# A change to a kernel

A Trainium2 kernel in Tile. Each change is traced through the code before it is run; then its result is given, and at the end why.

## The inputs

From the reference program:

~~~python
D_MODEL = 1024
BATCH = 1
SEQ = 256
DEPTH = 1
HEAD_DIM = 64
RWKV_HEADS = 8
RWKV_WIDTH = RWKV_HEADS * HEAD_DIM
ATT_HEADS = 8
ATT_WIDTH = ATT_HEADS * HEAD_DIM
IDX_HEADS = 8
IDX_DIM = 64
DECAY_RANK = 64
AAA_RANK = 64
GATE_RANK = 128
MAX_TOPK = 256
Q_BLOCK = 128
ROPE_THETA = 10000.0
D_FF = ((8 * D_MODEL // 3 + 255) // 256) * 256
NORM_EPS = 1e-6
LNX_EPS = 64e-5
RWKV_COLS = 3 * RWKV_WIDTH + DECAY_RANK + AAA_RANK + GATE_RANK
ATT_COLS = 3 * ATT_WIDTH
IDX_COLS = IDX_HEADS * IDX_DIM + IDX_DIM + IDX_HEADS
GATE_COLS = 2 * D_MODEL
IN_COLS = RWKV_COLS + ATT_COLS + IDX_COLS + GATE_COLS
GDN_HEADS = 8
GDN_DK = 128
GDN_DV = 128
GDN_CONV = 4
GDN_CHUNK = 64
DIL_PATTERN = ((128, 1), (512, 4), (2048, 16))
DIL_HEADS_PER_GROUP = 4
DIL_HD = 128
DIL_BLOCK = 128
N_EXPERTS = 64
TOP_K = 8
N_GROUPS = 8
TOPK_GROUPS = 4
D_EXPERT = 256
D_SHARED = 256
ROUTE_SCALE = 2.5
MOE_TOKEN_BLOCK = 512
EPS = 1e-6
GDN_QK_W = GDN_HEADS * GDN_DK
GDN_V_W = GDN_HEADS * GDN_DV
def setup_inputs(seed=0):
    out = dict(first_inputs(seed))
    for name, value in second_inputs(seed + 1).items():
        if name != "x":
            out[name + "_2"] = value
    return out
def setup_inputs(seed=0):
    import zlib
    import numpy as np
    out = dict(_drawn_inputs(seed))
    spreads = {}
    factors = {'k_k': 4.288,
     'lnx_b': 3.96,
     'g_mix_2': 2.706,
     'gdn_norm_g_2': 3.918,
     'dil_q_norm_g_2': 5.75,
     'dil_k_norm_g_2': 4.901}
    for name, (base, spread) in spreads.items():
        noise = np.random.default_rng([zlib.crc32(name.encode()), seed]).standard_normal(out[name].shape)
        drawn = base * np.exp(spread * noise) if base else spread * noise
        out[name] = __import__('jax').numpy.asarray(drawn.astype(out[name].dtype))
    for name, factor in factors.items():
        out[name] = (out[name] * factor).astype(out[name].dtype)
    return out
~~~

## The kernel

This version passes the check below. Parts that the changes do not touch are left out, as marked.

~~~python
from contextlib import ExitStack
import numpy as np
import concourse.bass as bass
import concourse.tile as tile
from concourse import mybir
F32 = mybir.dt.float32
F32R = mybir.dt.float32r
AF = mybir.ActivationFunctionType
ALU = mybir.AluOpType
AX = mybir.AxisListType
PSUM = bass.MemoryType.PSUM
D = 1024
S = 256
NB = D // 128
NEG = -1.0e30
MARK = -3.3e38
NW = 3
NR2 = 20
NSTAT = 4
NA = 12
KAPPA = float(np.exp(-0.5))
class Cols:
    def __init__(self):
        self.parts, self.at, self.n = [], {}, 0
    def add(self, name, a):
        a = np.asarray(a)
        if a.shape[0] < 128:
            a = np.concatenate([a, np.zeros((128 - a.shape[0],) + a.shape[1:], a.dtype)], 0)
        a = a.reshape(128, -1)
        self.at[name] = (self.n, a.shape[1])
        self.parts.append(a)
        self.n += a.shape[1]
    def array(self):
        return np.ascontiguousarray(np.concatenate(self.parts, 1))
def constants():
# ... lines 36 to 41 left out
    lev = []
# ... lines 43 to 46 left out
    c.add("cos", np.tile(np.cos(ang), (4, 1)).astype(f))
    c.add("sin", np.tile(np.concatenate([-np.sin(ang), np.sin(ang)], 0), (2, 1)).astype(f))
# ... lines 49 to 87 left out
    m.add("ltie", np.tile((np.arange(64)[None, :] < np.arange(64)[:, None]).astype(f), (2, 1)))
    m.add("iota", np.tile(np.arange(128, dtype=f), (128, 1)))
    add = np.zeros(64, f)
    add[:NSTAT] = 1.0e6 * (NSTAT - np.arange(NSTAT))
    m.add("keyrow", np.tile(add, (128, 1)))
    m.add("keycol", np.tile(add, 2)[:, None])
    m.add("ecol", np.where(p < 64, p, 0).astype(f)[:, None])
    m.add("cap", np.tile(np.where(np.arange(64) < NA, 128, 64).astype(f), (128, 1)))
    return c0, c, d, m
def fcols(v):
    v = np.asarray(v)
    return np.ascontiguousarray(v.reshape(-1, 128).T)
def wgroups(w, cols):
    k, n = w.shape
    return np.ascontiguousarray(
        w.reshape(k // 128, 128, n // cols, cols).transpose(2, 1, 0, 3).reshape(n // cols, 128, -1))
def lay_out(inp):
    A = {}
    P = Cols()
    x = np.asarray(inp["x"]).reshape(S, D)
    A["xT"] = np.ascontiguousarray(x.T.reshape(NB, 128, S).transpose(1, 0, 2).reshape(128, -1))
    w_in = np.asarray(inp["w_in"])
    rw, at, ix = 1792, 1792 + 1536, 1792 + 1536 + 584
    A["w_in"] = wgroups(np.concatenate([w_in[:, :at + 512], w_in[:, ix:]], 1), 256)
# ... lines 112 to 151 left out
    return A, P.at, cat
def body(tc, A, pat, cat, taps=None, upto=99):
    with ExitStack() as es:
        _body(es, tc, A, pat, cat, taps or {}, upto)
def _body(es, tc, A, pat, cat, taps, upto):
    nc = tc.nc
    pool = lambda name, bufs=1: es.enter_context(tc.tile_pool(name=name, bufs=bufs))
    cp = pool("const")
    wp = pool("wts")
    ap_ = pool("act")
    ps = es.enter_context(tc.tile_pool(name="ps", bufs=1, space=PSUM))
    xT = ap_.tile([128, NB, S], F32, name="hT", tag="s0", bufs=1)
    nc.sync.dma_start(out=xT.rearrange("p a b -> p (a b)"), in_=A["xT"])
    par = cp.tile(list(A["params"].shape), F32, name="par")
    nc.scalar.dma_start(out=par, in_=A["params"])
    cst = {}
    def load_consts(pool_, i):
        cst[i] = pool_.tile(list(A["consts%d" % i].shape), F32, name="cst%d" % i)
        nc.scalar.dma_start(out=cst[i], in_=A["consts%d" % i])
    load_consts(cp, 0)
    ones = cp.tile([128, 128], F32, name="ones")
    nc.vector.memset(ones, 1.0)
    def pcol(name, j=0, n=1):
        o = pat[name][0] + j
        return par[:, o:o + n]
    def cc(name, rows=128):
        i, o, n = cat[name]
        return cst[i][0:rows, o:o + n]
    ident = cc("ident")
    epsd = cp.tile([128, 4], F32, name="epsd")
    for i, v in enumerate((1e-6, 64e-5)):
        nc.vector.memset(epsd[:, i:i + 1], v)
    def tap(name, t):
        if name in taps:
            nc.sync.dma_start(out=taps[name], in_=t)
    def pt(tag, name, bufs):
        return ps.tile([128, 512], F32, name=name, tag=tag, bufs=bufs)
    def wload(src):
        n = src.shape[-1]
        t = wp.tile([128, 2048], F32, name="w", tag="w", bufs=NW)
        nc.sync.dma_start(out=t[:, :n], in_=src)
        return t[:, :n]
    def wsplit(w):
        out = []
        for o in range(0, w.shape[-1], 1024):
            x = w[:, o:min(o + 1024, w.shape[-1])]
            n = x.shape[-1]
            hi = wp.tile([128, 1024], F32R, name="wh", tag="wh", bufs=3)
            lo = wp.tile([128, 1024], F32R, name="wl", tag="wl", bufs=3)
            nc.scalar.copy(hi[:, :n], x)
            nc.vector.tensor_sub(lo[:, :n], x, hi[:, :n].bitcast(F32))
            out.append((hi[:, :n], lo[:, :n]))
        return out
    def wblocks(src, cols):
        for hi, lo in wsplit(wload(src)):
            for o in range(0, hi.shape[-1], cols):
                yield hi[:, o:o + cols], lo[:, o:o + cols]
    def mm3(out, lhs, rhs, first, last):
        (lh, ll), (rh, rl) = lhs, rhs
        kw = dict(skip_group_check=True)
        nc.tensor.matmul(out, lh, rh, start=first, stop=False, **kw)
        nc.tensor.matmul(out, lh, rl, start=False, stop=False, **kw)
        nc.tensor.matmul(out, ll, rh, start=False, stop=last, **kw)
    def dense_pair(src, u, nk=NB, m=256):
        p = pt("d", "dps", 4)
        for k, (wh, wl) in enumerate(wblocks(src, m)):
            for i in range((m + 127) // 128):
                c = slice(128 * i, min(m, 128 * (i + 1)))
                mm3(p[0:c.stop - c.start, 256 * i:256 * (i + 1)], (wh[:, c], wl[:, c]), (u[0][:, k, :], u[1][:, k, :]),
                    k == 0 and i == 0, k == nk - 1)
        return p
    def split_act(src, nblk, name, bufs=1):
        hi = ap_.tile([128, nblk, S], F32R, name=name + "h", tag=name + "h", bufs=bufs)
        lo = ap_.tile([128, nblk, S], F32R, name=name + "l", tag=name + "l", bufs=bufs)
        for b in range(nblk):
            nc.scalar.copy(hi[:, b, :], src[:, b, :])
            nc.vector.tensor_sub(lo[:, b, :], src[:, b, :], hi[:, b, :].bitcast(F32))
        return hi, lo
    def rms_scaled(h, gcol, out):
        sq = ap_.tile([128, NB, S], F32, name="sq", tag="s1", bufs=1)
        p = pt("d", "nps", 4)
        for b in range(NB):
            nc.scalar.activation(sq[:, b, :], h[:, b, :], AF.Square)
            nc.tensor.matmul(p[:, 0:S], ones, sq[:, b, :], start=b == 0, stop=b == NB - 1)
        sd = ap_.tile([128, S], F32, name="sd", tag="sd", bufs=1)
        nc.scalar.activation(sd, p[:, 0:S], AF.Sqrt, scale=1.0 / D, bias=epsd[:, 0:1])
        rs = ap_.tile([128, S], F32, name="rs", tag="rs", bufs=1)
        nc.vector.reciprocal(rs, sd)
        for b in range(NB):
            nc.vector.scalar_tensor_tensor(out[:, b, :], h[:, b, :], gcol(b), rs, op0=ALU.mult, op1=ALU.mult)
    def rms(h, gname, out):
        rms_scaled(h, lambda b: pcol(gname, b), out)
    u = ap_.tile([128, NB, S], F32, name="u", tag="s1", bufs=1)
    rms(xT, "norm1_g", u)
    uu = split_act(u, NB, "u")
    mx = es.enter_context(ExitStack())
    rp = mx.enter_context(tc.tile_pool(name="rwkv", bufs=1))
    load_consts(rp, 1)
    halves = (slice(0, 64), slice(64, 128))
    fl = lambda t: t.rearrange("p a b -> p (a b)")
    ck = lambda t: t.rearrange("p j (c t) -> p j c t", t=64)
    hc = lambda h: slice(64 * h, 64 * (h + 1))
    r2 = lambda name: rp.tile([128, 2, S], F32, name=name, tag="r2", bufs=NR2)
    r128 = lambda name: r2(name).rearrange("p a (b x) -> p (a b) x", x=128)
    omm = rp.tile([128, 14], F32, name="omm")
    nc.vector.tensor_scalar(omm, pcol("tshift_mu", 0, 14), -1.0, 1.0, op0=ALU.mult, op1=ALU.add)
    oka = rp.tile([128, 4], F32, name="oka")
    nc.vector.tensor_scalar(oka, pcol("k_a", 0, 4), -1.0, 1.0, op0=ALU.mult, op1=ALU.add)
    low = [fl(r2("low%d" % i)) for i in range(2)]
    for i in range(2):
        nc.scalar.dma_start(out=low[i], in_=A["lowrank"][:, 512 * i:512 * (i + 1)])
    def shift_group(g, dst):
        p = dense_pair(A["w_in"][g], uu)
        for i in range(2):
            j = 2 * g + i
            q = p[:, 256 * i:256 * (i + 1)]
            d = dst[:, i, :]
            nc.scalar.activation(d, q, AF.Copy, scale=omm[:, j:j + 1])
            nc.vector.scalar_tensor_tensor(d[:, 1:], q[:, 0:S - 1], pcol("tshift_mu", j), d[:, 1:],
                                           op0=ALU.mult, op1=ALU.add)
    def solve(ring, lev, NT, X, XT, nu, want):
        idb = ident.unsqueeze(1).to_broadcast([128, nu, 128])
        for li in range(6):
            last = li == 5
            nm = ring("nm").rearrange("p a (b c d) -> p (a b) c d", c=2, d=64)
            lm = cc(lev)[:, 128 * li:128 * (li + 1)].rearrange("p (a b) -> p a b", a=2)
            nc.gpsimd.tensor_tensor(nm, NT.unsqueeze(2).to_broadcast([128, nu, 2, 64]),
                                    lm.unsqueeze(1).to_broadcast([128, nu, 2, 64]), op=ALU.mult)
            nm = nm.rearrange("p u a b -> p u (a b)")
            def prod(lhs, rhs):
                p = pt("c", "sps", 4)
                for q in range(nu):
                    nc.tensor.matmul(p[:, 128 * q:128 * (q + 1)], lhs[:, q, :], rhs(q), start=True, stop=True)
                return p[:, 0:128 * nu].rearrange("p (u x) -> p u x", x=128)
            if li == 0:
                p = prod(nm, lambda q: ident)
                nc.vector.tensor_tensor(X, p, idb, op=ALU.add)
                nc.vector.tensor_tensor(XT, nm, idb, op=ALU.add)
                continue
            p = prod(nm, lambda q: X[:, q, :])
            T1 = ring("T1").rearrange("p a (b x) -> p (a b) x", x=128)
            nc.scalar.copy(T1, p)
            pX = prod(XT, lambda q: T1[:, q, :]) if not last or want == "X" else None
            pT = prod(T1, lambda q: XT[:, q, :]) if not last or want == "XT" else None
            if pX is not None:
                nc.vector.tensor_tensor(X, X, pX, op=ALU.add)
            if pT is not None:
                nc.vector.tensor_tensor(XT, XT, pT, op=ALU.add)
    lor0 = r2("lor0")
    shift_group(6, lor0)
    lor = rp.tile([128, 2, S], F32, name="lor")
    sgd = rp.tile([128, S], F32, name="sgd")
# ... lines 304 to 308 left out
    def rwkv(g, yT):
# ... lines 310 to 327 left out
        nc.scalar.activation(fl(Pv), fl(cpv), AF.Exp, scale=-KAPPA)
        nc.scalar.activation(fl(iP), fl(cum), AF.Exp, scale=KAPPA)
        nc.scalar.activation(fl(PP), fl(cum), AF.Exp, scale=-KAPPA)
        PC = rp.tile([128, 2, 4], F32, name="PC", tag="PC", bufs=2)
        nc.scalar.copy(PC, ck(PP)[:, :, :, 63])
        kk = r2("kk")
        kn = rp.tile([128, S], F32, name="kn", tag="t1", bufs=4)
        nc.gpsimd.memset(kn, 0.0)
        p = pt("c", "kps", 4)
        for j in range(2):
            nc.scalar.activation(kk[:, j, :], k[:, j, :], AF.Copy, scale=pcol("k_k", 2 * g + j))
            ksq = rp.tile([128, S], F32, name="ksq", tag="t1", bufs=4)
# ... lines 340 to 354 left out
        for j in range(2):
            rk = rp.tile([128, S], F32, name="rk", tag="t1", bufs=4)
# ... lines 357 to 360 left out
        zr = rp.tile([128, 2, 4, 2, 2, 64], F32, name="zr", tag="zr", bufs=1)
        nc.gpsimd.memset(zr[0:64, :, :, 1].rearrange("p a c b t -> p (a c) (b t)"), 0.0)
        nc.gpsimd.memset(zr[64:128, :, :, 0].rearrange("p a c b t -> p (a c) (b t)"), 0.0)
        for i, hf in enumerate(halves):
            for j in range(2):
                nc.vector.scalar_tensor_tensor(zr[hf, j, :, i, 0, :], ck(kk)[hf, j], -1.0, ck(Pv)[hf, j],
                                               op0=ALU.mult, op1=ALU.mult)
                nc.vector.tensor_tensor(zr[hf, j, :, i, 1, :], ck(r)[hf, j], ck(PP)[hf, j], op=ALU.mult)
        bh, kh = aa, km
        nc.vector.tensor_mul(fl(bh), fl(kk), fl(aa))
        nc.vector.tensor_mul(fl(bh), fl(bh), fl(iP))
        nc.vector.tensor_mul(fl(kh), fl(km), fl(iP))
        bp, kp = r2("bp"), r2("kp")
        for j in range(2):
            pc = PC[:, j, :].unsqueeze(2).to_broadcast([128, 4, 64])
            nc.gpsimd.tensor_tensor(ck(bp)[:, j], ck(bh)[:, j], pc, op=ALU.mult)
            nc.gpsimd.tensor_tensor(ck(kp)[:, j], ck(kh)[:, j], pc, op=ALU.mult)
        VT = rp.tile([128, 2, 2, 256], F32, name="VT", tag="VT", bufs=1)
        for i, hf in enumerate(halves):
            nc.gpsimd.memset(VT[hf, :, 1 - i, :], 0.0)
        BT, KT = r2("BT"), r2("KT")
        for n in range(2):
            tk = slice(128 * n, 128 * (n + 1))
            for src, dst in ((v, VT), (bp, BT), (kp, KT)):
                p = pt("c", "tps", 4)
                for j in range(2):
                    nc.tensor.transpose(p[:, 128 * j:128 * (j + 1)], src[:, j, tk], ident)
                if dst is VT:
                    for i, hf in enumerate(halves):
                        nc.scalar.copy(VT[hf, n, i, :], p[hf, 0:256])
                else:
                    nc.scalar.copy(dst[:, n], p[:, 0:256])
        MB = rp.tile([128, 2, 4, 2, 64], F32, name="MB", tag="MB", bufs=1)
        MK = rp.tile([128, 2, 4, 2, 64], F32, name="MK", tag="MK", bufs=1)
        rwm = cc("rwm").unsqueeze(1).to_broadcast([128, 4, 128])
        XT = rp.tile([128, 2, 4, 128], F32, name="XT", tag="XT", bufs=1)
        for n in range(2):
            for src, dst in ((bh, MB), (kh, MK)):
                p = pt("c", "mps", 4)
                for j in range(2):
                    for i, hf in enumerate(halves):
                        c = 2 * n + i
                        nc.tensor.matmul(p[hf, 256 * j:256 * (j + 1)], src[:, j, 64 * c:64 * (c + 1)],
                                         zr[:, j, c].rearrange("p a b t -> p (a b t)"), start=True, stop=True)
                nc.vector.tensor_tensor(dst[:, n].rearrange("p u a b -> p u (a b)"),
                                        p.rearrange("p (u x) -> p u x", x=128), rwm, op=ALU.mult)
            X = r128("X")
            solve(r2, "levt", MB[:, n, :, 0, :], X, XT[:, n], 4, "XT")
        Y, SAz = r2("Y"), r2("SAz")
        Wt = rp.tile([128, 256], F32, name="Wt", tag="t1", bufs=4)
        nc.gpsimd.memset(Wt, 0.0)
        nc.gpsimd.memset(SAz, 0.0)
        ST = None
        for c in range(4):
# ... lines 415 to 417 left out
            for h in range(4):
                nc.tensor.matmul(p[hf, hc(h)], MK[:, n, h, 0, :], VT[:, n, i, hc(h)], start=True, stop=c == 0)
                if c:
                    nc.tensor.matmul(p[hf, hc(h)], zr[:, h // 2, c, h % 2, 0, :], ST[:, h // 2, :], start=False, stop=True)
# ... lines 422 to 426 left out
            SN = None
            if c < 3:
# ... lines 429 to 435 left out
                SN = rp.tile([128, 2, 64], F32, name="SN", tag="SN", bufs=3)
# ... lines 437 to 448 left out
            ST = SN
        for n in range(2):
            y3 = Y[:, n].rearrange("p (h x) -> p h x", x=64)
            mv = rp.tile([128, 2, 4], F32, name="mv", tag="mv", bufs=2)
# ... lines 453 to 456 left out
            ysq = rp.tile([128, 256], F32, name="ysq", tag="t1", bufs=4)
# ... lines 458 to 465 left out
            for j in range(2):
                nc.vector.tensor_scalar(yT[:, j, 128 * n:128 * (n + 1)], p[:, 128 * j:128 * (j + 1)],
                                        pcol("lnx_g", 2 * g + j), pcol("lnx_b", 2 * g + j), op0=ALU.mult, op1=ALU.add)
        nc.vector.tensor_add(fl(yT), fl(yT), fl(bon))
        nc.vector.tensor_mul(fl(yT), fl(yT), fl(gg))
    yA = ap_.tile([128, 2, 4, S], F32R, name="yA", tag="s0", bufs=1)
    for g in range(2):
        y = r2("yT")
        rwkv(g, y)
        nc.scalar.copy(yA[:, 0, 2 * g:2 * g + 2], y)
        nc.vector.tensor_tensor(yA[:, 1, 2 * g:2 * g + 2], y, yA[:, 0, 2 * g:2 * g + 2].bitcast(F32), op=ALU.subtract)
        if "ya" in taps:
            nc.sync.dma_start(out=taps["ya"][:, 512 * g:512 * (g + 1)], in_=fl(y))
    if upto == 1:
        return
    dp = mx.enter_context(tc.tile_pool(name="dsa", bufs=1))
    def rope(p, outs):
        x = r2("rx")
        nc.scalar.copy(fl(x), p)
        y = r2("ry")
        for a in range(4):
            b = a ^ 1
            nc.gpsimd.dma_start(out=y[32 * a:32 * a + 32], in_=x[32 * b:32 * b + 32])
        cb = cc("cos").unsqueeze(1).to_broadcast([128, 2, S])
        sb = cc("sin").unsqueeze(1).to_broadcast([128, 2, S])
        nc.vector.tensor_tensor(x, x, cb, op=ALU.mult)
        nc.gpsimd.tensor_tensor(y, y, sb, op=ALU.mult)
        for rows, o in outs:
            nc.vector.tensor_tensor(o, x[rows], y[rows], op=ALU.add)
    every = slice(0, 128)
    kz = dp.tile([128, 4, 2, S], F32, name="kz", tag="kz")
    qq = dp.tile([128, 2, 4, S], F32, name="qq", tag="qq")
    qT, qi = qq[:, 0], qq[:, 1]
    vt = dp.tile([128, 2, 512], F32, name="vt")
    ki = dp.tile([128, 2, S], F32, name="ki")
    wi = dp.tile([128, 2, 8], F32, name="wi")
    for i, hf in enumerate(halves):
        nc.gpsimd.memset(kz[hf, :, 1 - i, :], 0.0)
        nc.gpsimd.memset(ki[hf, 1 - i, :], 0.0)
    p = dense_pair(A["w_ix"], uu, m=72)
    xi, xj = r2("xi"), r2("xj")
    nc.gpsimd.memset(xi[64:128, 0, :], 0.0)
    nc.scalar.copy(xi[0:72, 0, :], p[0:72, 0:S])
    for a in range(2):
        nc.gpsimd.dma_start(out=xj[32 * a:32 * a + 32, 0, :], in_=xi[32 * (a ^ 1):32 * (a ^ 1) + 32, 0, :])
    for n in range(2):
        p = pt("c", "wps", 4)
        nc.tensor.matmul(p[:, 0:8], xi[:, 0, 128 * n:128 * (n + 1)], cc("widx"), start=True, stop=True)
        nc.scalar.activation(wi[:, n, :], p[:, 0:8], AF.Copy, scale=float(64 ** -0.5 * 8 ** -0.5))
    nc.vector.tensor_tensor(xi[0:64, 1, :], xi[0:64, 0, :], cc("cos", 64), op=ALU.mult)
    nc.vector.tensor_tensor(xj[0:64, 1, :], xj[0:64, 0, :], cc("sin", 64), op=ALU.mult)
    nc.vector.tensor_tensor(ki[0:64, 0, :], xi[0:64, 1, :], xj[0:64, 1, :], op=ALU.add)
    nc.gpsimd.dma_start(out=ki[64:128, 1, :], in_=ki[0:64, 0, :])
    for i in range(2):
        rope(dense_pair(A["w_in"][13 + i], uu), [(every, qi[:, 2 * i:2 * i + 2])])
    for i in range(2):
        rope(dense_pair(A["w_in"][7 + i], uu), [(every, qT[:, 2 * i:2 * i + 2])])
    for i in range(2):
        rope(dense_pair(A["w_in"][9 + i], uu), [(hf, kz[hf, 2 * i:2 * i + 2, a, :]) for a, hf in enumerate(halves)])
    for i in range(2):
        p = pt("d", "vps", 4)
        for k, (wh, wl) in enumerate(wblocks(A["w_in"][11 + i], 256)):
            for n in range(2):
                tk = slice(128 * n, 128 * (n + 1))
                mm3(p[:, 256 * n:256 * (n + 1)], (uu[0][:, k, tk], uu[1][:, k, tk]), (wh, wl), k == 0 and n == 0, k == NB - 1)
        nc.scalar.copy(vt[:, :, 256 * i:256 * (i + 1)], p.rearrange("p (n c) -> p n c", n=2))
    gates = (ap_.tile([128, NB, S], F32, name="ga", tag="s1", bufs=1), dp.tile([128, NB, S], F32, name="gb"))
    for i in range(8):
        g = i % 4
        nc.scalar.activation(fl(gates[i // 4][:, 2 * g:2 * g + 2]), dense_pair(A["w_in"][15 + i], uu), AF.Sigmoid)
    yB = dp.tile([128, 2, 4, S], F32R, name="yB")
    def attend(n):
        tk = slice(128 * n, 128 * (n + 1))
        nk = 128 * (n + 1)
        sc = dp.tile([128, S], F32, name="sc", tag="sc", bufs=2)
        for j in range(4):
            p = pt("c", "ips", 4)
            p3 = p[:, 0:2 * nk].rearrange("p (a k) -> p a k", a=2)
            nc.tensor.matmul(p3, qi[:, j, tk], ki[:, :, 0:nk], start=True, stop=True)
            rl = r2("rl")
            nc.scalar.activation(rl[:, :, 0:nk], p3, AF.Relu)
            for a in range(2):
                h = 2 * j + a
                in1 = sc[:, 0:nk] if h else cc("caus%d" % n)
                nc.vector.scalar_tensor_tensor(sc[:, 0:nk], rl[:, a, 0:nk], wi[:, n, h:h + 1], in1, op0=ALU.mult, op1=ALU.add)
        for _ in range(8):
            m8 = dp.tile([128, 8], F32, name="m8", tag="m8", bufs=2)
            nc.vector.max(m8, sc[:, 0:nk])
            nc.vector.match_replace(sc[:, 0:nk], m8, sc[:, 0:nk], MARK)
        bias = dp.tile([128, S], F32, name="bias", tag="bias", bufs=2)
        nc.vector.tensor_scalar(bias[:, 0:nk], sc[:, 0:nk], -3.0e38, NEG, op0=ALU.is_gt, op1=ALU.mult)
        nc.vector.tensor_tensor(bias[:, 0:nk], bias[:, 0:nk], cc("caus%d" % n), op=ALU.add)
        pv = pt("c", "ops", 4)
        for j in range(4):
            p = pt("c", "qps", 4)
            p3 = p[:, 0:2 * nk].rearrange("p (a k) -> p a k", a=2)
            nc.tensor.matmul(p3, qT[:, j, tk], kz[:, j, :, 0:nk], start=True, stop=True)
            x = r2("lx")
            st = dp.tile([128, 2, 2], F32, name="st", tag="st", bufs=3)
            nc.vector.scalar_tensor_tensor(x[:, :, 0:nk], p3, 0.125, bias[:, 0:nk].unsqueeze(1).to_broadcast([128, 2, nk]),
                                           op0=ALU.mult, op1=ALU.add)
            nc.vector.reduce_max(st[:, 0, :], x[:, :, 0:nk], axis=AX.X)
            nc.vector.tensor_scalar(st[:, 0, :], st[:, 0, :], -1.0, None, op0=ALU.mult)
            for a in range(2):
                nc.scalar.activation(x[:, a, 0:nk], x[:, a, 0:nk], AF.Exp, bias=st[:, 0, a:a + 1], accum_out=st[:, 1, a:a + 1])
            nc.vector.reciprocal(st[:, 1, :], st[:, 1, :])
            for a in range(2):
                nc.gpsimd.tensor_scalar(x[:, a, 0:nk], x[:, a, 0:nk], st[:, 1, a:a + 1], None, op0=ALU.mult)
            p = pt("c", "xps", 4)
            for a in range(2):
                for b in range(n + 1):
                    nc.tensor.transpose(p[:, 128 * (a * (n + 1) + b):128 * (a * (n + 1) + b + 1)],
                                        x[:, a, 128 * b:128 * (b + 1)], ident)
            xt = fl(r2("xt"))
            nc.scalar.copy(xt[:, 0:2 * nk], p[:, 0:2 * nk])
            for b in range(n + 1):
                for a, hf in enumerate(halves):
                    o = 128 * (a * (n + 1) + b)
                    nc.tensor.matmul(pv[hf, 128 * j:128 * (j + 1)], vt[:, b, hc(2 * j + a)], xt[:, o:o + 128],
                                     start=b == 0, stop=b == n)
        pv3 = pv.rearrange("p (j t) -> p j t", j=4)
        nc.scalar.copy(yB[:, 0, :, tk], pv3)
        nc.vector.tensor_tensor(yB[:, 1, :, tk], pv3, yB[:, 0, :, tk].bitcast(F32), op=ALU.subtract)
    for n in range(2):
        attend(n)
    if "yb" in taps:
        t = ap_.tile([128, 4, S], F32, name="tapt")
        nc.vector.tensor_tensor(fl(t), fl(yB[:, 0]).bitcast(F32), fl(yB[:, 1]).bitcast(F32), op=ALU.add)
        tap("yb", fl(t))
    if upto == 2:
        return
    mg = tuple(ap_.tile([128, NB, S], F32R, name="mg" + x, tag="u" + x, bufs=1) for x in "hl")
    def merge(r2, mg, g, ga, gb, wa, wb, ya, yb, nka, nkb):
        t = []
        for sg, w, y, nk in ((ga, wa, ya, nka), (gb, wb, yb, nkb)):
            m = fl(r2("mrg"))
            nc.vector.tensor_tensor(m, sg, dense_pair(w, y, nk), op=ALU.mult)
            t.append(m)
        nc.gpsimd.tensor_tensor(t[0], t[0], t[1], op=ALU.add)
        o = slice(2 * g, 2 * g + 2)
        nc.scalar.copy(fl(mg[0][:, o]), t[0])
        nc.vector.tensor_sub(fl(mg[1][:, o]), t[0], fl(mg[0][:, o]).bitcast(F32))
    for g in range(4):
        o = slice(2 * g, 2 * g + 2)
        merge(r2, mg, g, fl(gates[0][:, o]), fl(gates[1][:, o]), A["wo_r"][g], A["wo_a"][g],
              (yA[:, 0], yA[:, 1]), (yB[:, 0], yB[:, 1]), 4, 4)
    xT = ap_.tile([128, NB, S], F32, name="hT1", tag="s0", bufs=1)
    for g in range(4):
        t = r2("xres")
        nc.scalar.dma_start(out=fl(t), in_=A["xT"][:, 512 * g:512 * (g + 1)])
        p = dense_pair(A["w_out"][g], mg)
        nc.vector.tensor_tensor(fl(xT[:, 2 * g:2 * g + 2]), p, fl(t), op=ALU.add)
    mx.close()
    tap("h1", fl(xT))
    if upto == 3:
        return
    fx = es.enter_context(ExitStack())
    fp = fx.enter_context(tc.tile_pool(name="ffn", bufs=2))
    def norm_split(gname):
        u = ap_.tile([128, NB, S], F32, name="u", tag="s1", bufs=1)
        rms(xT, gname, u)
        return split_act(u, NB, "u")
    def gated(fp, pg, pu, hi, lo):
        t = fp.tile([128, 512], F32, name="silu", tag="silu")
        nc.scalar.activation(t, pg, AF.Silu)
        nc.vector.tensor_tensor(t, t, pu, op=ALU.mult)
        nc.scalar.copy(hi, t)
        nc.vector.tensor_sub(lo, t, hi.bitcast(F32))
    def accumulate(acc, src, act, first, last):
        for k, (wh, wl) in enumerate(wblocks(src, 1024)):
            for ct in range(NB):
                c = slice(128 * ct, 128 * (ct + 1))
                o = 256 * (ct % 2)
                mm3(acc[ct // 2][:, o:o + 256], (wh[:, c], wl[:, c]), (act[0][:, k, :], act[1][:, k, :]),
                    first and k == 0 and ct % 2 == 0, last and k == 1)
    md = ap_.tile([128, 48], F32, name="md")
    ct = fp.tile([128, 8], F32, name="ct", bufs=1)
    nc.scalar.dma_start(out=ct, in_=A["cT"])
    nc.scalar.activation(ct, ct, AF.Silu)
    ada = fp.tile([128, 3, 2048], F32, name="ada", bufs=1)
    def ada_step(i):
# ... lines 647 to 657 left out
        row = fp.tile([128, 512], F32, name="row")
# ... lines 659 to 665 left out
    uu = norm_split("norm2_g")
    acc = [pt("c", "acc%d" % i, 4) for i in range(4)]
    for g in range(11):
        pg = dense_pair(A["ffn_in"][g], uu)
        pu = dense_pair(A["ffn_in"][11 + g], uu)
        act = (fp.tile([128, 2, S], F32R, name="acth"), fp.tile([128, 2, S], F32R, name="actl"))
# ... lines 672 to 683 left out
    bp = bx.enter_context(tc.tile_pool(name="b2", bufs=1))
    load_consts(bp, 2)
    def rms_mod(gname, o_sc, o_sh, hi, lo, keep=False):
        cf = ap_.tile([128, 8], F32, name="cf", tag="cf", bufs=2)
        nc.vector.scalar_tensor_tensor(cf, md[:, o_sc:o_sc + 8], 1.0, pcol(gname, 0, 8), op0=ALU.add, op1=ALU.mult)
        t = ap_.tile([128, NB, S], F32, name="u", tag="s1", bufs=1)
# ... lines 690 to 700 left out
    uu = tuple(ap_.tile([128, NB, S], F32R, name="u" + x, tag="u" + x, bufs=1) for x in "hl")
    rms_mod("g_mix_2", 8, 0, *uu)
    q2 = lambda name: bp.tile([128, 2, S], F32, name=name, tag="q2", bufs=14)
    q128 = lambda name: q2(name).rearrange("p a (b x) -> p (a b) x", x=128)
    ba = bp.tile([128, S], F32, name="ba")
# ... lines 706 to 708 left out
    gt = lambda name: bp.tile([128, 2, 8], F32, name=name)
    beta, gl, sp, sx, gc, egc, nbe, kds = [gt(n) for n in "beta gl sp sx gc egc nbe kds".split()]
    etot = bp.tile([128, 2, 2, 8], F32, name="etot")
    nal = bp.tile([128, 8], F32, name="nal")
# ... lines 713 to 738 left out
    def conv_silu(g, dst):
        p = dense_pair(A["w_in_2"][g], uu)
        for i in range(2):
            x = p[:, 256 * i:256 * (i + 1)]
            d = dst[:, i, :]
            tapc = lambda j: pcol("conv", 4 * (2 * g + i) + j)
            nc.scalar.activation(d, x, AF.Copy, scale=tapc(3))
            for sh in (1, 2, 3):
                nc.vector.scalar_tensor_tensor(d[:, sh:], x[:, 0:S - sh], tapc(3 - sh), d[:, sh:], op0=ALU.mult, op1=ALU.add)
        nc.scalar.activation(dst, dst, AF.Silu)
    def bcast_row(rows, r):
        p = pt("c", "rps", 4)
        nc.tensor.matmul(p[:, 0:S], ident[:, r:r + 1].to_broadcast([128, 128]), rows, start=True, stop=True)
        return p[:, 0:S]
    yA2 = bp.tile([128, 2, 8, S], F32R, name="yA2")
    def gdn(hp):
        qk = bp.tile([128, 2, 2, S], F32, name="qk", tag="qk", bufs=2)
# ... lines 756 to 761 left out
        rn = bp.tile([128, S], F32, name="rn", tag="rn", bufs=2)
# ... lines 763 to 792 left out
        N, QD = u64(q2("N")), u64(q2("QD"))
        p = pt("c", "kkp", 4)
        for n in range(2):
            for a in range(2):
                for i, hf in enumerate(halves):
                    ch = slice(64 * (2 * n + i), 64 * (2 * n + i + 1))
                    nc.tensor.matmul(p[hf, 128 * (2 * n + a):128 * (2 * n + a + 1)], qk[:, 1, a, ch], qk[:, :, a, ch], start=True, stop=True)
        p3 = p.rearrange("p (u b x) -> p u b x", u=4, b=2)
# ... lines 801 to 804 left out
        X, XT = q128("X"), q128("XT")
        solve(q2, "levn", N, X, XT, 4, "X")
# ... lines 807 to 814 left out
        VN = q2("VN")
        nc.gpsimd.memset(VN, 0.0)
        R = q2("R")
# ... lines 818 to 820 left out
        for c in range(4):
# ... lines 822 to 840 left out
            if c < 3:
# ... lines 842 to 844 left out
                SN = bp.tile([128, 256], F32, name="SN", tag="SN2", bufs=4)
# ... lines 846 to 860 left out
        ms = bp.tile([128, 4], F32, name="ms", tag="ms", bufs=2)
# ... lines 862 to 880 left out
    yB2 = bp.tile([128, 2, 4, S], F32R, name="yB2")
    gqk = bp.tile([128, 1], F32, name="gqk")
    nc.vector.tensor_tensor(gqk, pcol("dil_q_norm_g_2"), pcol("dil_k_norm_g_2"), op=ALU.mult)
    def dilated(sp_):
        qkd = bp.tile([128, 12, S], F32, name="qkd", tag="qkd", bufs=1)
        qd, kd = qkd[:, 0:6], qkd[:, 6:12]
        vd = bp.tile([128, 2, 6, 128], F32, name="vd", tag="vd", bufs=1)
        rn = bp.tile([128, S], F32, name="rnd", tag="rn", bufs=2)
# ... lines 889 to 906 left out
        rq = bp.tile([128, 2, 16], F32, name="rq", tag="rq", bufs=2)
# ... lines 908 to 918 left out
        pv = pt("c", "pvd", 4)
        for n in range(2):
# ... lines 921 to 923 left out
            for a in range(2):
                x = bp.tile([128, 3, S], F32, name="xd", tag="xd", bufs=2)
                st = bp.tile([128, 2], F32, name="std", tag="std", bufs=3)
# ... lines 927 to 954 left out
    if "yb2" in taps:
        t = ap_.tile([128, 4, S], F32, name="tapt")
# ... lines 957 to 960 left out
    mg = (bp.tile([128, NB, S], F32R, name="mgh2", tag="qkd", bufs=1),
          ap_.tile([128, NB, S], F32R, name="mgl2", tag="s1", bufs=1))
# ... lines 963 to 979 left out
    mp = ex.enter_context(tc.tile_pool(name="moe", bufs=1))
    load_consts(mp, 3)
    wr = mp.tile([128, 8, 64], F32, name="wr")
    nc.scalar.dma_start(out=fl(wr), in_=A["w_rt"])
    uu = tuple(ap_.tile([128, NB, S], F32R, name="u" + x, tag="u" + x, bufs=1) for x in "hl")
# ... lines 985 to 988 left out
    lgt = mp.tile([128, S], F32, name="lgt")
# ... lines 990 to 994 left out
    s64 = lambda name: mp.tile([128, 2, 64], F32, name=name)
# ... lines 996 to 998 left out
    gs = mp.tile([128, 2, 8], F32, name="gs")
    g8 = mp.tile([128, 16, 8], F32, name="g8")
# ... lines 1001 to 1004 left out
    t8 = mp.tile([128, 2, 8], F32, name="t8")
# ... lines 1006 to 1016 left out
    pc = mp.tile([128, 2, 128], F32, name="pc")
    den = mp.tile([128, 2], F32, name="den")
# ... lines 1019 to 1029 left out
    mdup = mp.tile([128, 2, 2, 64], F32, name="mdup")
# ... lines 1031 to 1036 left out
    cnt = mp.tile([128, 2], F32, name="cnt")
    nc.scalar.copy(cnt[:, 0:1], p[:, 192:193])
    nc.vector.tensor_tensor(cnt[:, 1:2], cnt[:, 0:1], cc("keycol"), op=ALU.add)
    key = mp.tile([128, 64], F32, name="key")
    nc.vector.tensor_tensor(key, p[:, 128:192], cc("keyrow"), op=ALU.add)
    gtk = mp.tile([128, 64], F32, name="gtk")
    nc.vector.scalar_tensor_tensor(gtk, key, cnt[:, 1:2], cc("ltie"), op0=ALU.is_equal, op1=ALU.mult)
    nc.vector.scalar_tensor_tensor(gtk, key, cnt[:, 1:2], gtk, op0=ALU.is_gt, op1=ALU.add)
    rank = mp.tile([128, 1], F32, name="rank")
    nc.vector.reduce_sum(rank, gtk, axis=AX.X)
    pi = mp.tile([128, 2, 64], F32, name="pi")
# ... lines 1048 to 1052 left out
    idx = mp.tile([1, 128], mybir.dt.int32, name="idx")
    nc.vector.memset(idx, 0)
    nc.vector.tensor_copy(idx[:, 0:64], p[0:1, 0:64])
    ovf = mp.tile([1, 64], F32, name="ovf")
    nc.vector.tensor_tensor(ovf, p[0:1, 64:128], cc("cap", 1), op=ALU.is_gt)
    trip = mp.tile([1, 2], F32, name="trip")
# ... lines 1059 to 1062 left out
    tripi = mp.tile([1, 2], mybir.dt.int32, name="tripi")
# ... lines 1064 to 1067 left out
    pct = mp.tile([128, S], F32, name="pct")
# ... lines 1069 to 1072 left out
    pcp = mp.tile([128, 2, 128], F32, name="pcp")
    nc.scalar.copy(pcp, p[:, 0:256].rearrange("p (n x) -> p n x", n=2))
    cwr = mp.tile([128, 2, 128], F32, name="cwr")
# ... lines 1076 to 1079 left out
    ht = [mp.tile([128, 2, D], F32R, name="ht%d" % i) for i in range(2)]
# ... lines 1081 to 1089 left out
    act = (mp.tile([128, 2, S], F32R, name="acth"), mp.tile([128, 2, S], F32R, name="actl"))
# ... lines 1091 to 1093 left out
    def eload(q):
# ... lines 1095 to 1098 left out
        for j in range(3):
            if nload[0] % 2:
                w = wp.tile([128, 2048], F32, name="w", tag="w", bufs=NW)
            else:
                w = mp.tile([128, 2048], F32, name="mw", tag="mw", bufs=4)
# ... lines 1104 to 1114 left out
    def group(qs):
        P = mp.tile([128, 2, 256], F32R, name="P", tag="P", bufs=2)
# ... lines 1117 to 1122 left out
        xg = mp.tile([128, NB, 256], F32, name="xg", tag="xg", bufs=2)
# ... lines 1124 to 1132 left out
        for i, q in enumerate(qs):
            m = 128 // len(q)
            sl = [slice(m * a, m * (a + 1)) for a in range(len(q))]
            W = [eload(e) for e in q]
# ... lines 1137 to 1147 left out
            cs = mp.tile([128, 1], F32, name="cs", tag="cs", bufs=3)
# ... lines 1149 to 1151 left out
            PT = mp.tile([128, 256], F32R, name="PT", tag="PT", bufs=2)
            nc.scalar.copy(PT, px[:, 0:256])
            sg = mp.tile([128, 256], F32, name="sgx", tag="sgx", bufs=2)
# ... lines 1155 to 1159 left out
            hT = mp.tile([128, 2, 128], F32, name="hT2", tag="hT2", bufs=2)
            nc.scalar.copy(fl(hT), ph[:, 0:256])
            yh = mp.tile([128, D], F32R, name="yh", tag="yh", bufs=2)
            yl = mp.tile([128, D], F32R, name="yl", tag="yl", bufs=2)
# ... lines 1164 to 1188 left out
    with tc.For_i(0, trips, 1) as it:
        q = it + base
        v = nc.sync.value_load(idx[0:1, bass.ds(q, 1)], min_val=0, max_val=63)
        W = [mp.tile([128, 2048], F32, name="mw", tag="mw", bufs=4) for j in range(3)]
        for j in range(3):
            nc.sync.dma_start(out=W[j], in_=A["w_exp"][bass.ds(v, 1), j].rearrange("a p c -> p (a c)"))
        cw = mp.tile([128, 2, 1], F32, name="cwc")
# ... lines 1196 to 1199 left out
        cwb = mp.tile([128, S], F32, name="cwb")
        nc.scalar.copy(cwb, p[:, 0:S])
        hf32 = mp.tile([128, 2, S], F32, name="hf32")
# ... lines 1203 to 1217 left out
def kernel(**inputs):
    import concourse.bacc as _bacc
    from concourse.bass_utils import run_bass_kernel_spmd as _run
    A, pat, cat = lay_out({n: np.asarray(a) for n, a in inputs.items()})
    nc = _bacc.Bacc("TRN2", target_bir_lowering=False, num_devices=1, dynamic_dma_scratch_size=2048)
    aps, arrays = {}, {}
    for n, a in A.items():
        arrays[f"in_{n}_dram"] = np.ascontiguousarray(a)
        aps[n] = nc.dram_tensor(f"in_{n}_dram", a.shape, mybir.dt.from_np(a.dtype), kind="ExternalInput").ap()
    aps["out"] = nc.dram_tensor("out_0_dram", (128, NB * S), F32, kind="ExternalOutput").ap()
# ... lines 1228 to 1233 left out
~~~

## The check

Each version is built for the chip and then run in the instruction-level simulator with its race detector on. The run must end, and the outputs must be finite and agree with the reference within bounds. A version can fail by a data race, a semaphore race, a deadlock, NaN or inf, wrong values, a read of memory that it has not written, or a refusal by the build. The simulator fills memory that was never written with NaN and refuses most reads of bytes that still belong to an earlier tile. Tile gives a tile its slot at its first write; tiles of one tag take their slots in the order in which the code first writes them, while other ready work may be reordered; a deadlock over slots is found when the kernel is built.

## Change 1, to the kernel above

~~~diff
--- before.py
+++ after.py
@@ -15,7 +15,7 @@
 NEG = -1.0e30
 MARK = -3.3e38
 NW = 3
-NR2 = 20
+NR2 = 14
 NSTAT = 4
 NA = 12
 KAPPA = float(np.exp(-0.5))
@@ -269,11 +269,12 @@
             nc.scalar.activation(d, q, AF.Copy, scale=omm[:, j:j + 1])
             nc.vector.scalar_tensor_tensor(d[:, 1:], q[:, 0:S - 1], pcol("tshift_mu", j), d[:, 1:],
                                            op0=ALU.mult, op1=ALU.add)
-    def solve(ring, lev, NT, X, XT, nu, want):
+    nmt = lambda name: rp.tile([128, 2, S], F32, name=name, tag="nm", bufs=2)
+    def solve(ring, nmr, lev, NT, X, XT, nu, want):
         idb = ident.unsqueeze(1).to_broadcast([128, nu, 128])
         for li in range(6):
             last = li == 5
-            nm = ring("nm").rearrange("p a (b c d) -> p (a b) c d", c=2, d=64)
+            nm = nmr("nm").rearrange("p a (b c d) -> p (a b) c d", c=2, d=64)
             lm = cc(lev)[:, 128 * li:128 * (li + 1)].rearrange("p (a b) -> p a b", a=2)
             nc.gpsimd.tensor_tensor(nm, NT.unsqueeze(2).to_broadcast([128, nu, 2, 64]),
                                     lm.unsqueeze(1).to_broadcast([128, nu, 2, 64]), op=ALU.mult)
@@ -358,7 +359,7 @@
             p = pt("c", "bps", 4)
             nc.tensor.matmul(p[:, 0:S], cc("blk64"), rk, start=True, stop=True)
             nc.vector.tensor_tensor(bon[:, j, :], v[:, j, :], p[:, 0:S], op=ALU.mult)
-        zr = rp.tile([128, 2, 4, 2, 2, 64], F32, name="zr", tag="zr", bufs=1)
+        zr = rp.tile([128, 2, 4, 2, 2, 64], F32, name="zr", tag="zr", bufs=2)
         nc.gpsimd.memset(zr[0:64, :, :, 1].rearrange("p a c b t -> p (a c) (b t)"), 0.0)
         nc.gpsimd.memset(zr[64:128, :, :, 0].rearrange("p a c b t -> p (a c) (b t)"), 0.0)
         for i, hf in enumerate(halves):
@@ -375,7 +376,7 @@
             pc = PC[:, j, :].unsqueeze(2).to_broadcast([128, 4, 64])
             nc.gpsimd.tensor_tensor(ck(bp)[:, j], ck(bh)[:, j], pc, op=ALU.mult)
             nc.gpsimd.tensor_tensor(ck(kp)[:, j], ck(kh)[:, j], pc, op=ALU.mult)
-        VT = rp.tile([128, 2, 2, 256], F32, name="VT", tag="VT", bufs=1)
+        VT = rp.tile([128, 2, 2, 256], F32, name="VT", tag="VT", bufs=2)
         for i, hf in enumerate(halves):
             nc.gpsimd.memset(VT[hf, :, 1 - i, :], 0.0)
         BT, KT = r2("BT"), r2("KT")
@@ -390,10 +391,10 @@
                         nc.scalar.copy(VT[hf, n, i, :], p[hf, 0:256])
                 else:
                     nc.scalar.copy(dst[:, n], p[:, 0:256])
-        MB = rp.tile([128, 2, 4, 2, 64], F32, name="MB", tag="MB", bufs=1)
-        MK = rp.tile([128, 2, 4, 2, 64], F32, name="MK", tag="MK", bufs=1)
+        MB = rp.tile([128, 2, 4, 2, 64], F32, name="MB", tag="MB", bufs=2)
+        MK = rp.tile([128, 2, 4, 2, 64], F32, name="MK", tag="MK", bufs=2)
         rwm = cc("rwm").unsqueeze(1).to_broadcast([128, 4, 128])
-        XT = rp.tile([128, 2, 4, 128], F32, name="XT", tag="XT", bufs=1)
+        XT = rp.tile([128, 2, 4, 128], F32, name="XT", tag="XT", bufs=2)
         for n in range(2):
             for src, dst in ((bh, MB), (kh, MK)):
                 p = pt("c", "mps", 4)
@@ -405,7 +406,7 @@
                 nc.vector.tensor_tensor(dst[:, n].rearrange("p u a b -> p u (a b)"),
                                         p.rearrange("p (u x) -> p u x", x=128), rwm, op=ALU.mult)
             X = r128("X")
-            solve(r2, "levt", MB[:, n, :, 0, :], X, XT[:, n], 4, "XT")
+            solve(r2, nmt, "levt", MB[:, n, :, 0, :], X, XT[:, n], 4, "XT")
         Y, SAz = r2("Y"), r2("SAz")
         Wt = rp.tile([128, 256], F32, name="Wt", tag="t1", bufs=4)
         nc.gpsimd.memset(Wt, 0.0)
@@ -468,24 +469,23 @@
                                         pcol("lnx_g", 2 * g + j), pcol("lnx_b", 2 * g + j), op0=ALU.mult, op1=ALU.add)
         nc.vector.tensor_add(fl(yT), fl(yT), fl(bon))
         nc.vector.tensor_mul(fl(yT), fl(yT), fl(gg))
-    yA = ap_.tile([128, 2, 4, S], F32R, name="yA", tag="s0", bufs=1)
+    yAB = ap_.tile([128, 2, 4, S], F32, name="yAB", tag="s0", bufs=1)
+    yA, yB = yAB[:, 0], yAB[:, 1]
+    yAB = ap_.tile([128, 2, 4, S], F32, name="yAB", tag="s0", bufs=1)
+    yA, yB = yAB[:, 0], yAB[:, 1]
+    def rwkv_out(g):
+        rwkv(g, yA[:, 2 * g:2 * g + 2])
     for g in range(2):
-        y = r2("yT")
-        rwkv(g, y)
-        nc.scalar.copy(yA[:, 0, 2 * g:2 * g + 2], y)
-        nc.vector.tensor_tensor(yA[:, 1, 2 * g:2 * g + 2], y, yA[:, 0, 2 * g:2 * g + 2].bitcast(F32), op=ALU.subtract)
-        if "ya" in taps:
-            nc.sync.dma_start(out=taps["ya"][:, 512 * g:512 * (g + 1)], in_=fl(y))
-    if upto == 1:
-        return
+        rwkv_out(g)
     dp = mx.enter_context(tc.tile_pool(name="dsa", bufs=1))
+    d2 = lambda name: dp.tile([128, 2, S], F32, name=name, tag="d2", bufs=6)
     def rope(p, outs):
-        x = r2("rx")
+        x = d2("rx")
         nc.scalar.copy(fl(x), p)
-        y = r2("ry")
+        y = d2("ry")
         for a in range(4):
             b = a ^ 1
-            nc.gpsimd.dma_start(out=y[32 * a:32 * a + 32], in_=x[32 * b:32 * b + 32])
+            nc.sync.dma_start(out=y[32 * a:32 * a + 32], in_=x[32 * b:32 * b + 32])
         cb = cc("cos").unsqueeze(1).to_broadcast([128, 2, S])
         sb = cc("sin").unsqueeze(1).to_broadcast([128, 2, S])
         nc.vector.tensor_tensor(x, x, cb, op=ALU.mult)
@@ -503,11 +503,11 @@
         nc.gpsimd.memset(kz[hf, :, 1 - i, :], 0.0)
         nc.gpsimd.memset(ki[hf, 1 - i, :], 0.0)
     p = dense_pair(A["w_ix"], uu, m=72)
-    xi, xj = r2("xi"), r2("xj")
+    xi, xj = d2("xi"), d2("xj")
     nc.gpsimd.memset(xi[64:128, 0, :], 0.0)
     nc.scalar.copy(xi[0:72, 0, :], p[0:72, 0:S])
     for a in range(2):
-        nc.gpsimd.dma_start(out=xj[32 * a:32 * a + 32, 0, :], in_=xi[32 * (a ^ 1):32 * (a ^ 1) + 32, 0, :])
+        nc.sync.dma_start(out=xj[32 * a:32 * a + 32, 0, :], in_=xi[32 * (a ^ 1):32 * (a ^ 1) + 32, 0, :])
     for n in range(2):
         p = pt("c", "wps", 4)
         nc.tensor.matmul(p[:, 0:8], xi[:, 0, 128 * n:128 * (n + 1)], cc("widx"), start=True, stop=True)
@@ -515,7 +515,7 @@
     nc.vector.tensor_tensor(xi[0:64, 1, :], xi[0:64, 0, :], cc("cos", 64), op=ALU.mult)
     nc.vector.tensor_tensor(xj[0:64, 1, :], xj[0:64, 0, :], cc("sin", 64), op=ALU.mult)
     nc.vector.tensor_tensor(ki[0:64, 0, :], xi[0:64, 1, :], xj[0:64, 1, :], op=ALU.add)
-    nc.gpsimd.dma_start(out=ki[64:128, 1, :], in_=ki[0:64, 0, :])
+    nc.sync.dma_start(out=ki[64:128, 1, :], in_=ki[0:64, 0, :])
     for i in range(2):
         rope(dense_pair(A["w_in"][13 + i], uu), [(every, qi[:, 2 * i:2 * i + 2])])
     for i in range(2):
@@ -529,11 +529,6 @@
                 tk = slice(128 * n, 128 * (n + 1))
                 mm3(p[:, 256 * n:256 * (n + 1)], (uu[0][:, k, tk], uu[1][:, k, tk]), (wh, wl), k == 0 and n == 0, k == NB - 1)
         nc.scalar.copy(vt[:, :, 256 * i:256 * (i + 1)], p.rearrange("p (n c) -> p n c", n=2))
-    gates = (ap_.tile([128, NB, S], F32, name="ga", tag="s1", bufs=1), dp.tile([128, NB, S], F32, name="gb"))
-    for i in range(8):
-        g = i % 4
-        nc.scalar.activation(fl(gates[i // 4][:, 2 * g:2 * g + 2]), dense_pair(A["w_in"][15 + i], uu), AF.Sigmoid)
-    yB = dp.tile([128, 2, 4, S], F32R, name="yB")
     def attend(n):
         tk = slice(128 * n, 128 * (n + 1))
         nk = 128 * (n + 1)
@@ -542,7 +537,7 @@
             p = pt("c", "ips", 4)
             p3 = p[:, 0:2 * nk].rearrange("p (a k) -> p a k", a=2)
             nc.tensor.matmul(p3, qi[:, j, tk], ki[:, :, 0:nk], start=True, stop=True)
-            rl = r2("rl")
+            rl = d2("rl")
             nc.scalar.activation(rl[:, :, 0:nk], p3, AF.Relu)
             for a in range(2):
                 h = 2 * j + a
@@ -560,7 +555,7 @@
             p = pt("c", "qps", 4)
             p3 = p[:, 0:2 * nk].rearrange("p (a k) -> p a k", a=2)
             nc.tensor.matmul(p3, qT[:, j, tk], kz[:, j, :, 0:nk], start=True, stop=True)
-            x = r2("lx")
+            x = d2("lx")
             st = dp.tile([128, 2, 2], F32, name="st", tag="st", bufs=3)
             nc.vector.scalar_tensor_tensor(x[:, :, 0:nk], p3, 0.125, bias[:, 0:nk].unsqueeze(1).to_broadcast([128, 2, nk]),
                                            op0=ALU.mult, op1=ALU.add)
@@ -576,22 +571,22 @@
                 for b in range(n + 1):
                     nc.tensor.transpose(p[:, 128 * (a * (n + 1) + b):128 * (a * (n + 1) + b + 1)],
                                         x[:, a, 128 * b:128 * (b + 1)], ident)
-            xt = fl(r2("xt"))
+            xt = fl(d2("xt"))
             nc.scalar.copy(xt[:, 0:2 * nk], p[:, 0:2 * nk])
             for b in range(n + 1):
                 for a, hf in enumerate(halves):
                     o = 128 * (a * (n + 1) + b)
                     nc.tensor.matmul(pv[hf, 128 * j:128 * (j + 1)], vt[:, b, hc(2 * j + a)], xt[:, o:o + 128],
                                      start=b == 0, stop=b == n)
-        pv3 = pv.rearrange("p (j t) -> p j t", j=4)
-        nc.scalar.copy(yB[:, 0, :, tk], pv3)
-        nc.vector.tensor_tensor(yB[:, 1, :, tk], pv3, yB[:, 0, :, tk].bitcast(F32), op=ALU.subtract)
+        nc.scalar.copy(yB[:, :, tk], pv.rearrange("p (j t) -> p j t", j=4))
     for n in range(2):
         attend(n)
-    if "yb" in taps:
-        t = ap_.tile([128, 4, S], F32, name="tapt")
-        nc.vector.tensor_tensor(fl(t), fl(yB[:, 0]).bitcast(F32), fl(yB[:, 1]).bitcast(F32), op=ALU.add)
-        tap("yb", fl(t))
+    gates = (ap_.tile([128, NB, S], F32, name="ga", tag="s1", bufs=1), rp.tile([128, NB, S], F32, name="gb", tag="zr", bufs=2))
+    for i in range(8):
+        g = i % 4
+        nc.scalar.activation(fl(gates[i // 4][:, 2 * g:2 * g + 2]), dense_pair(A["w_in"][15 + i], uu), AF.Sigmoid)
+    tap("ya", fl(yA))
+    tap("yb", fl(yB))
     if upto == 2:
         return
     mg = tuple(ap_.tile([128, NB, S], F32R, name="mg" + x, tag="u" + x, bufs=1) for x in "hl")
@@ -605,10 +600,18 @@
         o = slice(2 * g, 2 * g + 2)
         nc.scalar.copy(fl(mg[0][:, o]), t[0])
         nc.vector.tensor_sub(fl(mg[1][:, o]), t[0], fl(mg[0][:, o]).bitcast(F32))
+    ysp = []
+    for y, tag in ((yA, "zr"), (yB, "kz")):
+        t = (dp if tag == "kz" else rp).tile([128, 2, 4, S], F32R, name="ysp", tag=tag, bufs=1 if tag == "kz" else 2)
+        for j in range(2):
+            o = slice(2 * j, 2 * j + 2)
+            nc.scalar.copy(t[:, 0, o], y[:, o])
+            nc.vector.tensor_tensor(t[:, 1, o], y[:, o], t[:, 0, o].bitcast(F32), op=ALU.subtract)
+        ysp.append((t[:, 0], t[:, 1]))
     for g in range(4):
         o = slice(2 * g, 2 * g + 2)
         merge(r2, mg, g, fl(gates[0][:, o]), fl(gates[1][:, o]), A["wo_r"][g], A["wo_a"][g],
-              (yA[:, 0], yA[:, 1]), (yB[:, 0], yB[:, 1]), 4, 4)
+              ysp[0], ysp[1], 4, 4)
     xT = ap_.tile([128, NB, S], F32, name="hT1", tag="s0", bufs=1)
     for g in range(4):
         t = r2("xres")
@@ -803,7 +806,7 @@
             nc.vector.scalar_tensor_tensor(N[:, u, :], p3[:, u, 1, :], nbeta[:, n, h:h + 1], dn[:, u, :], op0=ALU.mult, op1=ALU.mult)
         nc.vector.tensor_tensor(QD, p3[:, :, 0, :], dt, op=ALU.mult)
         X, XT = q128("X"), q128("XT")
-        solve(q2, "levn", N, X, XT, 4, "X")
+        solve(q2, q2, "levn", N, X, XT, 4, "X")
         kd, bv = q128("kd"), q128("bv")
         for src, dst, fac in ((qk[:, 1], kd, kds), (vv, bv, beta)):
             p = pt("c", "ktp", 4)
~~~

### Trace

1. The diff, hunk by hunk.
 - `NR2 = 14`: tag "r2" drops from 20 to 14 slots of 2 KiB per partition.
 - `solve` gains `nmr`; `nmt` gives tag "nm", 2 slots in `rp`. The rwkv call passes `nmt`, the gdn call passes `q2`.
 - "zr", "VT", "MB", "MK" and "XT" go from 1 slot to 2.
 - `yA` and the "yT" tile become views of one F32 `yAB` in tag "s0". `yAB` is created twice. The `upto == 1` exit goes.
 - `d2`: tag "d2", 6 slots in `dp`, takes rx, ry, xi, xj, rl, lx and xt. The partition-swapping DMAs go from `nc.gpsimd` to `nc.sync`.
 - The gates move behind `attend`; `gb` goes into tag "zr". The `yB` tile of `dp` goes, and `attend` writes F32 `yB`.
 - `ysp` splits yA into tag "zr" and yB into tag "kz"; `merge` reads these.

2. Does "r2" at 14 slots deadlock? `low` holds 2 through both groups. Lines 310 to 327 and 340 to 354 are partly left out, so this count uses the printed names. Around the three Exp lines, low (2), r, k, v, aa, gg, Pv, iP and PP give 10; `cum` and `cpv` are the tiles of PP and Pv. kk and km then give 2+3+2+3+2 = 12; bon is the tile of k. At `bp, kp` the holders are low, v, gg, bon, bh (aa), kh (km), bp and kp: 9. BT and KT make 11. With v, bp and kp dead after their transposes, X and one T1 make 10. "yT" and "nm" no longer draw from this tag. The printed lines stay under 14; an unseen temporary could narrow that.

3. Does "nm" with 2 slots block `solve`? Level 0 reads nm in `prod` and in the XT add; later levels read it in the first `prod` only. No nm outlives its level, so the third nm waits for level 0's reads, which depend on nothing later. T1 is likewise local to its level. The gdn call supplies seven arguments matching the new signature, and `q2` keeps its old ring there.

4. Do the second slots rely on contents of the first? Each `rwkv` call clears `zr[0:64, ..., 1]` and `zr[64:128, ..., 0]`, and the `zr[hf, j, :, i, ...]` lines fill the other halves, so all 128 partitions are written. For VT, the memset covers `1 - i` and the copies cover `i` for n = 0 and 1. MB and MK are filled by `dst[:, n]` over the full 512 columns, and XT[:, n] by level 0. Group 1 on fresh slots reads no unwritten byte.

5. The double `yAB` in tag "s0", one slot: does the first tile hold the slot against the second? Only views are taken of the first; no instruction writes or reads it. A slot is given at first write, so it never gets one. The second is first written in `rwkv(0, ...)`, after `hT` has served its last reader, the first `rms`. The reload of x for the residual uses A["xT"] through "xres", so `hT` is not needed again. `hT1` takes "s0" in the w_out loop, after the ysp lines read yA and yB. The order of holders is consistent.

6. Who writes yA and yB before the ysp lines read them? yA: g = 0 writes blocks 0:2, g = 1 blocks 2:4, each through `yT[:, j, 128*n:...]` for j, n in {0,1}, then add and mul in place. `fl(yT)` merges two adjacent blocks of 256, contiguous inside `yAB`. yB: attend(0) writes tokens 0:128 of 4 blocks, attend(1) the rest; the source is pv viewed [128, 4, 128], matching `yB[:, :, tk]`. All 8 KiB are written.

7. Tag "zr", two slots, both of 8 KiB: zr(g0), zr(g1), gb, ysp(yA). gb is 8·256·4 = 8192 bytes, ysp 2·4·256·4 = 8192. First writes occur in that order. gb waits for the readers of zr(g0) and ysp for those of zr(g1); the last such readers are matmuls of the chunk loop, none of which needs gb or ysp. gb and the yA split are then both held through `merge`, in two slots: no cycle.

8. Tag "kz", one slot: kz is 4·2·256·4 = 8192 bytes and ysp(yB) the same. kz is last read by the `qT` matmuls of attend(1). The yB split reads yB, finished after those. Operands: ScalarE and VectorE, SBUF to SBUF, into F32R, whose low part subtracts the bitcast of the rounded high part, the form the kernel uses elsewhere. `merge` then indexes `u[0][:, k, :]` for k = 0..3 of [128, 4, 256], as ysp supplies.

9. Do the gates moved back still find `uu`? mg takes "uh" and "ul", first written in merge(0). The eight gate `dense_pair` calls read `uu` and come earlier in code, and the slots turn over after uu's readers. All eight pairs (blocks 0, 2, 4, 6 of ga and gb) are written before merge reads them.

10. The DMAs moved to `nc.sync`. The Trainium skill (DMA page) states that a DMA from SP is hardware-generated and that two DMAs on one engine are not ordered; a reader needs the completion semaphore. Readers of y, xj and ki are engine instructions with a tile dependency on the DMA, so Tile draws the wait. The copy is F32 to F32, no cast, 32 or 64 partitions in dim 0: legal on that queue. A queue stall: rope's DMA waits for `nc.scalar.copy(fl(x), p)`, whose weights were loaded by earlier sync DMAs; later loads need nothing from it backwards. No cycle.

11. "d2", 6 slots: xi and xj live until the ki add and `wi`; rope takes 2 more, released at its final add; attend's rl, lx and xt are each consumed inside one j. At most four or five are wanted with no hold across iterations. It closes.

12. Space. rp changes by −12 (r2) +4 (nm) +8 (zr) +4·4 = +16 KiB; dp by +12 −8 −8 = −4 KiB. Net +12 KiB. Bytes after: wts 49152; act about 35072; rp without constants about 90824; dp about 39088; ones and epsd about 544. Sum 214680. Against 224 KiB less the 2048 scratch bytes of `dynamic_dma_scratch_size`, 227328, this leaves 12648 for par, consts0 and consts1. The named columns (levt 768, cos and sin 512, caus 384, rwm 128, blk64 128, widx 8, ident 128) come to 8224 bytes, par perhaps 1 KiB more. Lines of `constants` and `lay_out` are left out, so the total cannot be completed; what prints leaves around 3 KiB.

13. PSUM is unchanged in tags and counts; pv, now read only by one ScalarE copy, loses a VectorE reader.

14. Weighing: no certain fault appears. The residual risks are the incomplete space sum and unseen r2 temporaries. The riskiest new access is ysp(yA) in a former zr slot beside gb, closed by `bufs=2` on "zr" and the order of first writes. The version is expected to pass.

Verdict before the run: it passes the check (chance of passing: 80 in 100).

### Result

The version passed the check.

## Why change 1 passed

A near version read memory that it had not written, or went out of bounds:

~~~text
RuntimeError: Attempt to read data for sbuf tensor yAB_212 (id: 30) accessed memory that's potentially conflicting with
  - hT_67 (line 163, 
~~~

From that version to this one:

~~~diff
--- before.py
+++ after.py
@@ -16,5 +16,5 @@
 MARK = -3.3e38
 NW = 3
-NR2 = 16
+NR2 = 14
 NSTAT = 4
 NA = 12
@@ -270,9 +270,10 @@
             nc.vector.scalar_tensor_tensor(d[:, 1:], q[:, 0:S - 1], pcol("tshift_mu", j), d[:, 1:],
                                            op0=ALU.mult, op1=ALU.add)
-    def solve(ring, lev, NT, X, XT, nu, want):
+    nmt = lambda name: rp.tile([128, 2, S], F32, name=name, tag="nm", bufs=2)
+    def solve(ring, nmr, lev, NT, X, XT, nu, want):
         idb = ident.unsqueeze(1).to_broadcast([128, nu, 128])
         for li in range(6):
             last = li == 5
-            nm = ring("nm").rearrange("p a (b c d) -> p (a b) c d", c=2, d=64)
+            nm = nmr("nm").rearrange("p a (b c d) -> p (a b) c d", c=2, d=64)
             lm = cc(lev)[:, 128 * li:128 * (li + 1)].rearrange("p (a b) -> p a b", a=2)
             nc.gpsimd.tensor_tensor(nm, NT.unsqueeze(2).to_broadcast([128, nu, 2, 64]),
@@ -406,5 +407,5 @@
                                         p.rearrange("p (u x) -> p u x", x=128), rwm, op=ALU.mult)
             X = r128("X")
-            solve(r2, "levt", MB[:, n, :, 0, :], X, XT[:, n], 4, "XT")
+            solve(r2, nmt, "levt", MB[:, n, :, 0, :], X, XT[:, n], 4, "XT")
         Y, SAz = r2("Y"), r2("SAz")
         Wt = rp.tile([128, 256], F32, name="Wt", tag="t1", bufs=4)
@@ -475,5 +476,6 @@
     def rwkv_out(g):
         rwkv(g, yA[:, 2 * g:2 * g + 2])
-    rwkv_out(0)
+    for g in range(2):
+        rwkv_out(g)
     dp = mx.enter_context(tc.tile_pool(name="dsa", bufs=1))
     d2 = lambda name: dp.tile([128, 2, S], F32, name=name, tag="d2", bufs=6)
@@ -805,5 +807,5 @@
         nc.vector.tensor_tensor(QD, p3[:, :, 0, :], dt, op=ALU.mult)
         X, XT = q128("X"), q128("XT")
-        solve(q2, "levn", N, X, XT, 4, "X")
+        solve(q2, q2, "levn", N, X, XT, 4, "X")
         kd, bv = q128("kd"), q128("bv")
         for src, dst, fac in ((qk[:, 1], kd, kds), (vv, bv, beta)):
~~~

The place where it could most easily have broken is the merged tile `yAB` in tag "s0", which reuses the single slot of the first `hT`. The split reads all of it: `nc.scalar.copy(t[:, 0, o], y[:, o])` and the subtraction after it take blocks 0:2 and 2:4 of yA. The only writers of yA are the `rwkv` calls, two blocks each, through `yA[:, 2 * g:2 * g + 2]`.

The line that keeps it right is `for g in range(2): rwkv_out(g)`. Group 1 fills blocks 2:4, and `attend` fills yB.

The near version has `rwkv_out(0)` alone. Blocks 2:4 of yA then have no writer, and those bytes still belong to `hT`. That fits the message: a read for `yAB_212` met memory "potentially conflicting with" `hT_67`. The message does not name the reading instruction; it is likely the yA split at j = 1.

The other differing hunks, `NR2` and the "nm" ring, touch neither tile. The check's own rule decides the case: the simulator refuses most reads of bytes that still belong to an earlier tile, this one among them.

On a chip. No chip run of this version is shown, and a pass in the simulator leaves that open.

The trace in hindsight. Step 6 decided it: it counts g = 0 and g = 1 as the writers of yA before the split. Step 5 rightly finds that the first of the two `yAB` tiles is never written and takes no slot.

Step 3 is false in "supplies seven arguments": `solve(q2, q2, "levn", N, X, XT, 4, "X")` supplies eight, which matches the new signature.

The byte sums of step 12 recount correctly, but the total rested on left-out lines of `constants` and `lay_out`. Step 2 rested on left-out lines of `rwkv`, including how long `low` lives. The pass settles both doubts for the build: the space fits and 14 "r2" slots do not deadlock.

To carry over. When separate result tiles are merged into one tile on a reused slot, list the writers of every block that a later read covers, loop trip by loop trip; a missing trip leaves bytes of the earlier tile to be read.
